# A change to a kernel

A Trainium2 kernel in Tile for eight cores. Each change is traced through the code before it is run; then its result is given, and at the end why.

## The inputs

From the reference program:

~~~python
D_MODEL = 1024
BATCH = 1
SEQ = 512
DEPTH = 2
CHUNK = 64
D_MIX = D_MODEL
D_CONV = D_MIX // 2
D_POOL = D_MIX - D_CONV
CONV_HEADS = 8
CONV_WIDTH = 31
POOL_WINDOWS = (2, 4, 8, 16)
N_POOL_GROUPS = len(POOL_WINDOWS)
POOL_GROUP = D_POOL // N_POOL_GROUPS
D_IN = 2 * D_CONV + D_POOL
PEER_HEADS = 8
N_KEYS = 128
N_EXPERTS = N_KEYS * N_KEYS
D_KEY = 256
D_HALF = D_KEY // 2
PEER_TOPK = 16
PEER_BLOCK = 128
EPS = 1e-6
kernel_name = "hybrid_conv_pool_peer_encoder"
_drawn_inputs = setup_float32
def setup_float32(seed: int = 0) -> dict:
    key = jax.random.key(0)
    ks = jax.random.split(key, 24)
    f32 = jnp.float32
    D = D_MODEL
    def nrm(k, shape, scale):
        return jax.random.normal(k, shape, f32) * scale
    return {
        "x": nrm(ks[0], (BATCH, SEQ, D), 1.0),
        "c": nrm(ks[1], (BATCH, D), 1.0),
        "w_ada": nrm(ks[2], (DEPTH, D, 6 * D), 0.5 * D ** -0.5),
        "b_ada": nrm(ks[3], (DEPTH, 6 * D), 0.02),
        "norm1_g": 1.0 + nrm(ks[4], (DEPTH, D), 0.05),
        "norm2_g": 1.0 + nrm(ks[5], (DEPTH, D), 0.05),
        "w_in": nrm(ks[6], (DEPTH, D, D_IN), D ** -0.5),
        "w_out": nrm(ks[7], (DEPTH, D_MIX, D), D_MIX ** -0.5),
        "conv_w": nrm(ks[8], (DEPTH, CONV_WIDTH, D_CONV), CONV_WIDTH ** -0.5),
        "conv_b": nrm(ks[9], (DEPTH, D_CONV), 0.02),
        "conv_ln_g": 1.0 + nrm(ks[10], (DEPTH, D_CONV), 0.05),
        "conv_ln_b": nrm(ks[11], (DEPTH, D_CONV), 0.02),
        "pool_w": nrm(ks[12], (DEPTH, N_POOL_GROUPS, POOL_GROUP, POOL_GROUP), POOL_GROUP ** -0.5),
        "pool_b": nrm(ks[13], (DEPTH, N_POOL_GROUPS, POOL_GROUP), 0.02),
        "pool_scale": 1.0 + nrm(ks[14], (DEPTH, D_POOL), 0.1),
        "peer_wq": nrm(ks[15], (DEPTH, D, PEER_HEADS * D_KEY), D ** -0.5),
        "peer_keys": nrm(ks[16], (DEPTH, PEER_HEADS, 2, N_KEYS, D_HALF), D_HALF ** -0.5),
        "peer_u": nrm(ks[17], (DEPTH, N_EXPERTS, D), D ** -0.5),
        "peer_v": nrm(ks[18], (DEPTH, N_EXPERTS, D), (PEER_HEADS * PEER_TOPK) ** -0.5),
        "final_g": 1.0 + nrm(ks[19], (D,), 0.05),
    }
def setup_float32(seed=0):
    import zlib
    import numpy as np
    out = dict(_drawn_inputs(seed))
    spreads = {}
    factors = {'norm1_g': 3.355,
     'norm2_g': 8.0,
     'conv_b': 8.0,
     'conv_ln_g': 5.498,
     'conv_ln_b': 8.0,
     'pool_b': 8.0,
     'peer_wq': 2.858,
     'peer_keys': 2.828,
     'peer_u': 3.158,
     'peer_v': 2.842}
    for name, (base, spread) in spreads.items():
        noise = np.random.default_rng([zlib.crc32(name.encode()), seed]).standard_normal(out[name].shape)
        drawn = base * np.exp(spread * noise) if base else spread * noise
        out[name] = __import__('jax').numpy.asarray(drawn.astype(out[name].dtype))
    for name, factor in factors.items():
        out[name] = (out[name] * factor).astype(out[name].dtype)
    return out
def setup_inputs():
    return {k: jnp.asarray(v).astype(jnp.bfloat16) for k, v in setup_float32(0).items()}
~~~

## The kernel

This version passes the check below. Lines that stand in the diff are not repeated here, as marked.

~~~python
import numpy as np
import concourse.bass as bass
from concourse import mybir
from concourse.kernels.custom_comms.mesh import tile_mesh_allgather_device, tile_mesh_alltoall_device
AF = mybir.ActivationFunctionType
ALU = mybir.AluOpType
AX = mybir.AxisListType
F32 = mybir.dt.float32
BF = mybir.dt.bfloat16
F16 = mybir.dt.float16
U32 = mybir.dt.uint32
I32 = mybir.dt.int32
GROUPS = [list(range(8))]
EPS = 1e-6
CORES = ("core_a", "core_b", "hbm")
def input_shard_spec():
    return {
        "x": (None, CORES, None),
        "w_ada": (None, None, CORES),
        "b_ada": (None, CORES),
        "conv_w": (None, None, CORES),
        "conv_b": (None, CORES),
        "pool_w": (None, ("core_a", "core_b"), None, "hbm"),
        "pool_b": (None, ("core_a", "core_b"), "hbm"),
        "pool_scale": (None, CORES),
        "peer_u": (None, CORES, None),
        "peer_v": (None, CORES, None),
    }
def _core_table():
    t = np.zeros((8, 128, 24), np.float32)
    for r in range(8):
        g = r // 2
        w = 2 << g
        t[r, :, 0:4] = [1.0, float(g >= 1), float(g >= 2), float(g >= 3)]
        t[r, :, 4] = 1.0 / w
        t[r, :, 8:24] = 1.0 / np.minimum(np.arange(16) + 1.0, float(w))
    return t.reshape(8 * 128, 24)
def kernel(tc, ins, outs):
    nc = tc.nc
    V, S, P, T = nc.vector, nc.scalar, nc.gpsimd, nc.tensor
    out = outs[0]
    with tc.sbuf_pool(name="sb", bufs=1) as sb, tc.psum_pool(name="ps", bufs=1) as ps:
        def st(shape, dt, name, tag=None, bufs=None):
            kw = {}
            if tag is not None:
                kw["tag"] = tag
            if bufs is not None:
                kw["bufs"] = bufs
            return sb.tile(shape, dt, name=name, **kw)
        def pt(shape, dt, name, tag, bufs):
            return ps.tile(shape, dt, name=name, tag=tag, bufs=bufs)
        def gather(o, i, pat="R p f -> S p R f"):
            tile_mesh_allgather_device(tc, o, i, pat, replica_groups=GROUPS)
        def a2a(o, i):
            tile_mesh_alltoall_device(tc, o, i, replica_groups=GROUPS)
# ... lines 56 to 78 stand in the diff
            for h in range(2):
                w = st([128, 4, 768], BF, f"wada{l}{h}", tag="u", bufs=3)
                pace(w[0:1, 0, 0:1], src)
# ... lines 82 to 87 stand in the diff
        P.iota(iotaf[:], pattern=[[1, 128]], base=0, channel_multiplier=-1, allow_small_or_imprecise_dtypes=True)
        idb = st([128, 128], BF, "idb")
        V.tensor_scalar(out=idb[:], in0=iotaf[:], scalar1=0.0, scalar2=None, op0=ALU.is_equal)
        idh = st([128, 128], F16, "idh")
        V.tensor_scalar(out=idh[:], in0=iotaf[:], scalar1=0.0, scalar2=None, op0=ALU.is_equal)
        id2 = st([128, 64], BF, "id2")
        V.tensor_tensor(out=id2[:], in0=idb[:, 0:64], in1=idb[:, 64:128], op=ALU.add)
        ones = st([128, 128], F32, "ones")
        V.memset(ones[:], 1.0 / 1024)
# ... lines 97 to 120 stand in the diff
        mods = {}
        def make_mod(l):
            mp = pt([128, 512], F32, f"mp{l}", "pM", 2)
            for cb in range(6):
                for k in range(8):
                    T.matmul(mp[:, 2 * cb:2 * cb + 2], lhsT=wada[l][k // 4][:, k % 4, 128 * cb:128 * cb + 128], rhs=condb[:, k, :], start=(k == 0), stop=(k == 7))
            mpc = st([128, 12], F32, f"mpc{l}")
            V.tensor_copy(out=mpc[:], in_=mp[:, 0:12])
# ... lines 129 to 143 stand in the diff
            w = {}
            w["wi"] = st([128, 8, 256], BF, f"wi{l}", tag="oh", bufs=3)
            src = ins["w_in"][l]
# ... lines 147 to 156 stand in the diff
            T.transpose(cps[:, 0:32], w["cw"][:], idb[0:32, 0:32])
            cwt = st([128, 32], BF, f"cwt{l}", tag="cwt", bufs=2)
            V.tensor_scalar(out=cwt[:], in0=cps[:, 0:32], scalar1=0.5, scalar2=None, op0=ALU.mult)
            dg = st([128, 31, 64], BF, f"dg{l}", tag="oh", bufs=3)
            P.tensor_tensor(out=dg[:], in0=id2[:].unsqueeze(1).broadcast_to([128, 31, 64]), in1=cwt[:, 0:31].unsqueeze(2).broadcast_to([128, 31, 64]), op=ALU.mult)
            w["dg"] = dg
            return w
        def load_wo(l, src=None):
            wo = st([128, 8, 1024], BF, f"wo{l}", tag="wo", bufs=1)
            pace(wo[0:1, 0, 0:1], src)
            pace(wo[64:65, 0, 0:1], src)
            nc.sync.dma_start(out=wo[0:64, :, :], in_=ins["w_out"][l, 0:512, :].rearrange("(r p) n -> p r n", p=64))
            nc.sync.dma_start(out=wo[64:128, :, :], in_=ins["w_out"][l, 512:1024, :].rearrange("(r p) n -> p r n", p=64))
            return wo
        def load_wq(l, src=None):
            ts = []
            for j in range(8):
                w = st([128, 2048], BF, f"wq{l}{j}", tag="wv", bufs=8)
                pace(w[0:1, 0:1], src)
                nc.sync.dma_start(out=w[:], in_=ins["peer_wq"][l, 128 * j:128 * j + 128, :])
                ts.append(w)
            return ts
        def load_v(l):
            ts = []
            for j in range(8):
                w = st([128, 2, 1024], BF, f"v{l}{j}", tag="wv", bufs=8)
                nc.sync.dma_start(out=w[:], in_=ins["peer_v"][l, 256 * j:256 * j + 256, :].rearrange("(q p) d -> p q d", p=128))
                ts.append(w)
            return ts
        uts = {0: [], 1: []}
        def load_u(l, j, src=None):
            w = st([128, 4, 1024], BF, f"u{l}{j}", tag="u", bufs=3)
# ... lines 189 to 204 stand in the diff
            nc.sync.dma_start(out=kn[:], in_=ins["peer_keys"][l].rearrange("h p k d -> k (h p) d"))
            kt = st([128, 16, 128], BF, f"kt{l}", tag="kt", bufs=1)
            for h in range(2):
                kp = pt([128, 1024], BF, f"kp{l}{h}", "pT", 1)
                for j in range(8):
                    T.transpose(kp[:, 128 * j:128 * j + 128], kn[:, 8 * h + j, :], idb[:])
                V.tensor_copy(out=kt[:, 8 * h:8 * h + 8, :].rearrange("p a b -> p (a b)"), in_=kp[:])
            return kt
        def rsqrt(v, name):
            n = v.shape[0]
            def f(nm, dt=F32):
                return st([n, 64], dt, f"{nm}{name}", tag=nm, bufs=1)
# ... lines 217 to 228 stand in the diff
            S.activation(sq[:], x[:], AF.Square)
            rp = pt([128, 512], F32, f"rp{name}", "pM", 2)
# ... lines 231 to 248 stand in the diff
            for nm, t in (("hi", hi), ("lo", lo)):
                g = st([128, 8, 512], F16, f"hg{nm}{l}", tag="r8", bufs=3)
# ... lines 251 to 262 stand in the diff
            V.scalar_tensor_tensor(out=u[:], in0=th[:], scalar=1.0, in1=zc[0:64, :], op0=ALU.add, op1=ALU.mult)
            V.tensor_copy(out=upad[0:64, 30:542], in_=u[:])
# ... lines 265 to 271 stand in the diff
            for t_ in (zp, sA, sB):
                P.memset(t_[:, 0:16], 0.0)
            S.activation(zp[:, 16:528], zq[:], AF.Copy)
            cur = zp
            for i, dst in enumerate((sA, sB, sA, sB)):
                sh = 1 << i
                V.scalar_tensor_tensor(out=dst[:, 16:528], in0=cur[:, 16 - sh:528 - sh], scalar=coret[:, i:i + 1], in1=cur[:, 16:528], op0=ALU.mult, op1=ALU.add)
                cur = dst
            pf = st([128, 512], F32, f"pf{l}", tag="m", bufs=6)
            V.scalar_tensor_tensor(out=pf[:], in0=cur[:, 16:528], scalar=coret[:, 4:5], in1=zp[:, 16:528], op0=ALU.mult, op1=ALU.subtract)
            V.tensor_tensor(out=pf[:, 0:16], in0=cur[:, 16:32], in1=coret[:, 8:24], op=ALU.mult)
            V.tensor_tensor(out=pf[:, 0:16], in0=pf[:, 0:16], in1=zp[:, 16:32], op=ALU.subtract)
            ph = st([128, 512], F16, f"ph{l}", tag="ph", bufs=2)
            V.tensor_copy(out=ph[:], in_=pf[:])
            pl = st([128, 512], F16, f"pl{l}", tag="ph", bufs=2)
            V.tensor_tensor(out=pl[:], in0=pf[:], in1=ph[:], op=ALU.subtract)
            pp = pt([128, 512], F32, f"pp{l}", "pV", 2)
            T.matmul(pp[64:128, :], lhsT=w["pw"][:], rhs=ph[:], start=True, stop=False)
            T.matmul(pp[64:128, :], lhsT=w["pw"][:], rhs=pl[:], start=False, stop=True)
            ys = st([128, 8, 64], F32, f"ys{l}", tag="ysm", bufs=1)
            S.activation(ys[0:64].rearrange("p a b -> p (a b)"), cv[:], AF.Identity, bias=vec[0:64, R_CB + l:R_CB + l + 1])
            ps2 = st([128, 2], F32, f"ps2{l}")
            V.tensor_scalar(out=ps2[64:128, 0:1], in0=vec[64:128, R_PS + l:R_PS + l + 1], scalar1=2.0, scalar2=None, op0=ALU.mult)
            V.tensor_scalar(out=ys[64:128].rearrange("p a b -> p (a b)"), in0=pp[64:128, :], scalar1=vec[64:128, R_PB + l:R_PB + l + 1], scalar2=ps2[64:128, 0:1], op0=ALU.add, op1=ALU.mult)
# ... lines 296 to 311 stand in the diff
            V.tensor_tensor(out=yc[:], in0=yc[:], in1=bc(vec[0:64, R_LB + 8 * l:R_LB + 8 * l + 8]), op=ALU.add)
            th2 = st([64, 8, 64], F32, f"th2{l}", tag="m", bufs=6)
            S.activation(th2[:], yc[:], AF.Tanh, scale=0.5)
            V.scalar_tensor_tensor(out=yr[0:64].rearrange("p a b -> p (a b)"), in0=th2[:].rearrange("p a b -> p (a b)"), scalar=1.0, in1=yc[:].rearrange("p a b -> p (a b)"), op0=ALU.add, op1=ALU.mult)
            yh = st([128, 8, 64], F16, f"yh{l}", tag="hi", bufs=1)
            V.tensor_copy(out=yh[:], in_=yr[:])
            yl = st([128, 8, 64], F16, f"yl{l}", tag="lo", bufs=1)
            V.tensor_tensor(out=yl[:], in0=yr[:], in1=yh[:], op=ALU.subtract)
            mx = pt([128, 512], F32, f"mx{l}", "pA", 2)
# ... lines 321 to 332 stand in the diff
            gather(hg[:], hi[:])
            on_h2(hg[0:1, 0, 0:1])
            qs = []
            for g in range(2):
                qp = pt([128, 512], F32, f"qp{l}{g}", "pM", 2)
                for j in range(8):
                    c0 = 128 * (8 * g + j)
                    for i, t in enumerate((hi, lo)):
                        for b in range(8):
                            T.matmul(qp[:, 64 * j:64 * j + 64], lhsT=wq[b][:, c0:c0 + 128], rhs=t[:, 64 * b:64 * b + 64], start=(i == 0 and b == 0), stop=(i == 1 and b == 7))
                qh = st([128, 8, 64], F16, f"qh{l}{g}", tag="qh", bufs=2)
                S.activation(qh[:].rearrange("p a b -> p (a b)"), qp[:], AF.Copy)
                ql = st([128, 8, 64], F16, f"ql{l}{g}", tag="ql", bufs=2)
                V.tensor_tensor(out=ql[:].rearrange("p a b -> p (a b)"), in0=qp[:], in1=qh[:].rearrange("p a b -> p (a b)"), op=ALU.subtract)
# ... lines 347 to 353 stand in the diff
                    for p in range(2):
# ... lines 355 to 360 stand in the diff
                    s2 = st([128, 128], F32, f"s2{l}{c}{r}", tag="s2", bufs=2)
                    V.max(out=tv[:, r, 0:8], in_=sp[:, r, :])
                    V.max_index(out=ti[:, r, 0:8], in_max=tv[:, r, 0:8], in_values=sp[:, r, :])
                    V.match_replace(out=s2[:], in_to_replace=tv[:, r, 0:8], in_values=sp[:, r, :], imm_value=-3.0e38)
                    V.max(out=tv[:, r, 8:16], in_=s2[:])
                    V.max_index(out=ti[:, r, 8:16], in_max=tv[:, r, 8:16], in_values=s2[:])
                tif = st([128, 4, 16], F16, f"tif{l}{c}", tag="tif", bufs=2)
                V.tensor_copy(out=tif[:], in_=ti[:])
                comb = st([128, 2, 16, 16], F32, f"cb{l}{c}", tag="cb", bufs=1)
                tvv = tv[:].rearrange("q (h p) k -> q h p k", p=2)
                for h2 in range(2):
                    V.tensor_tensor(out=comb[:, h2], in0=tv[:, 2 * h2, :].unsqueeze(2).broadcast_to([128, 16, 16]), in1=tv[:, 2 * h2 + 1, :].unsqueeze(1).broadcast_to([128, 16, 16]), op=ALU.add)
                bv = st([128, 2, 16], F32, f"bv{l}{c}", tag="bv", bufs=2)
                bj = st([128, 2, 16], U32, f"bj{l}{c}", tag="bj", bufs=2)
                for h2 in range(2):
                    cf = comb[:, h2].rearrange("q a b -> q (a b)")
                    c2 = st([128, 256], F32, f"c2{l}{c}{h2}", tag="c2", bufs=2)
                    V.max(out=bv[:, h2, 0:8], in_=cf)
                    V.max_index(out=bj[:, h2, 0:8], in_max=bv[:, h2, 0:8], in_values=cf)
                    V.match_replace(out=c2[:], in_to_replace=bv[:, h2, 0:8], in_values=cf, imm_value=-3.0e38)
                    V.max(out=bv[:, h2, 8:16], in_=c2[:])
                    V.max_index(out=bj[:, h2, 8:16], in_max=bv[:, h2, 8:16], in_values=c2[:])
# ... lines 383 to 391 stand in the diff
                abf = st([128, 2, 2, 16], F16, f"abf{l}{c}", tag="abf", bufs=2)
                V.tensor_copy(out=abf[:], in_=ab[:])
                pk = st([128, 3, 2, 16], F32, f"pk{l}{c}", tag="pk", bufs=2)
                for p in range(2):
                    e1 = st([128, 2, 16, 16], F16, f"e1{l}{c}{p}", tag="e1", bufs=2)
                    for h2 in range(2):
# ... lines 398 to 408 stand in the diff
                    def pb(j):
                        return pqh[:, j, 16 * h:16 * h + 16].unsqueeze(1).broadcast_to([128, 128, 16])
                    oh1 = st([128, 128, 16], F16, f"oh1{l}{c}{h}", tag="oh", bufs=3)
                    V.tensor_tensor(out=oh1[:], in0=iotae[:], in1=pb(0), op=ALU.is_equal)
                    V.tensor_tensor(out=oh1[:], in0=oh1[:], in1=pb(2), op=ALU.mult)
                    oh2 = st([128, 128, 16], F16, f"oh2{l}{c}{h}", tag="oh", bufs=3)
                    V.tensor_tensor(out=oh2[:], in0=iotae[:], in1=pb(1), op=ALU.is_equal)
                    for q in range(4):
# ... lines 417 to 423 stand in the diff
                a2a(g[:].rearrange("p r i t -> p r (i t)"), gs[:])
                return g
            aw = st([128, 16, 2, 8, 32], F16, f"aw{l}", tag="wo", bufs=1)
            def a_tile(e):
                ap = pt([128, 512], F32, f"ap{l}{e}", "pA", 2)
# ... lines 429 to 494 stand in the diff
        ob = st([128, 8, 64], BF, "ob", tag="hi", bufs=1)
        V.tensor_tensor(out=ob[:], in0=t[:], in1=bc(vec[:, R_FG:R_FG + 8]), op=ALU.mult)
        op = pt([128, 1024], BF, "op", "pT", 1)
        for b in range(8):
            h = b // 4
            T.transpose(op[64 * h:64 * h + 64, 128 * (b % 4):128 * (b % 4) + 128], ob[:, b, :], idb[:])
        os_ = st([128, 512], BF, "os_", tag="lo", bufs=1)
        V.tensor_copy(out=os_[:], in_=op[:, 0:512])
        og = st([128, 8, 512], BF, "og", tag="r8", bufs=3)
        gather(og[:], os_[:])
        for h in range(2):
            nc.sync.dma_start(out=out[0, :, 512 * h:512 * h + 512].rearrange("(r t) n -> t r n", t=64), in_=og[64 * h:64 * h + 64])
~~~

## The check

Each version is built for the chip and then run in the instruction-level simulator with its race detector on. The run must end, and the outputs must be finite and agree with the reference within bounds. A version can fail by a data race, a semaphore race, a deadlock, NaN or inf, wrong values, a read of memory that it has not written, or a refusal by the build. The simulator fills memory that was never written with NaN and refuses most reads of bytes that still belong to an earlier tile. Tile gives a tile its slot at its first write; tiles of one tag take their slots in the order in which the code first writes them, while other ready work may be reordered; a deadlock over slots is found when the kernel is built.

## Change 1, to the kernel above

~~~diff
--- before.py
+++ after.py
@@ -56,23 +56,22 @@
         def pace(tile_, src):
             if src is not None:
                 P.tensor_copy(out=tile_, in_=src)
+        def after(a, b):
+            info = mybir.DependencyInfo(mybir.DependencyClass.NoSync, mybir.DependencyReason.DATA)
+            tc.add_manual_dep(a.ins, b.ins.name, info, reason="order")
         table = nc.inline_tensor(_core_table())
         pid = nc.sync.partition_id()
+        rowa = st([64, 128], BF, "rowa")
         rows = st([128, 128], BF, "rows")
+        R_C, R_B, R_N1 = 0, 8, 32
+        R_N2, R_FG, R_LG, R_LB, R_CB, R_PB, R_PS = 0, 16, 32, 48, 64, 66, 68
+        V.memset(rowa[:], 0.0)
         V.memset(rows[:], 0.0)
-        R_N1, R_N2, R_FG, R_B, R_C, R_LG, R_LB, R_CB, R_PB, R_PS = 0, 16, 32, 40, 52, 60, 76, 92, 94, 96
         xin = st([64, 1024], BF, "xin", tag="m", bufs=6)
-        nc.sync.dma_start(out=rows[R_C:R_C + 8, :], in_=ins["c"].rearrange("o (b p) -> (o b) p", p=128))
-        nc.sync.dma_start(out=rows[R_B:R_B + 12, :], in_=ins["b_ada"].rearrange("l (b p) -> (l b) p", p=128))
-        nc.scalar.dma_start(out=rows[R_N1:R_N1 + 16, :], in_=ins["norm1_g"].rearrange("l (b p) -> (l b) p", p=128))
-        nc.scalar.dma_start(out=rows[R_N2:R_N2 + 16, :], in_=ins["norm2_g"].rearrange("l (b p) -> (l b) p", p=128))
-        nc.scalar.dma_start(out=rows[R_FG:R_FG + 8, :], in_=ins["final_g"].rearrange("(b p) -> b p", p=128))
-        nc.scalar.dma_start(out=rows[R_LG:R_LG + 16, 0:64], in_=ins["conv_ln_g"].rearrange("l (b p) -> (l b) p", p=64))
-        nc.scalar.dma_start(out=rows[R_LB:R_LB + 16, 0:64], in_=ins["conv_ln_b"].rearrange("l (b p) -> (l b) p", p=64))
-        nc.scalar.dma_start(out=rows[R_CB:R_CB + 2, 0:64], in_=ins["conv_b"][:, :])
-        nc.scalar.dma_start(out=rows[R_PB:R_PB + 2, 64:128], in_=ins["pool_b"].rearrange("l g p -> l (g p)"))
-        nc.scalar.dma_start(out=rows[R_PS:R_PS + 2, 64:128], in_=ins["pool_scale"][:, :])
-        nc.sync.dma_start(out=xin[:], in_=ins["x"][0])
+        nc.sync.dma_start(out=rowa[R_C:R_C + 8, :], in_=ins["c"].rearrange("o (b p) -> (o b) p", p=128))
+        nc.scalar.dma_start(out=xin[:], in_=ins["x"][0])
+        nc.sync.dma_start(out=rowa[R_B:R_B + 12, :], in_=ins["b_ada"].rearrange("l (b p) -> (l b) p", p=128))
+        nc.scalar.dma_start(out=rowa[R_N1:R_N1 + 16, :], in_=ins["norm1_g"].rearrange("l (b p) -> (l b) p", p=128))
         wada = {}
         def load_wada(l, src=None):
             wada[l] = []
@@ -82,6 +81,19 @@
                 nc.sync.dma_start(out=w[:], in_=ins["w_ada"][l, 512 * h:512 * h + 512, :].rearrange("(k p) n -> p k n", p=128))
                 wada[l].append(w)
         load_wada(0)
+        cws = {}
+        for l in range(2):
+            cws[l] = st([32, 128], BF, f"cw{l}")
+            V.memset(cws[l][:], 0.0)
+            nc.scalar.dma_start(out=cws[l][0:31, 0:64], in_=ins["conv_w"][l])
+            nc.scalar.dma_start(out=cws[l][0:31, 64:128], in_=ins["conv_w"][l])
+        nc.scalar.dma_start(out=rows[R_N2:R_N2 + 16, :], in_=ins["norm2_g"].rearrange("l (b p) -> (l b) p", p=128))
+        nc.scalar.dma_start(out=rows[R_FG:R_FG + 8, :], in_=ins["final_g"].rearrange("(b p) -> b p", p=128))
+        nc.scalar.dma_start(out=rows[R_LG:R_LG + 16, 0:64], in_=ins["conv_ln_g"].rearrange("l (b p) -> (l b) p", p=64))
+        nc.scalar.dma_start(out=rows[R_LB:R_LB + 16, 0:64], in_=ins["conv_ln_b"].rearrange("l (b p) -> (l b) p", p=64))
+        nc.scalar.dma_start(out=rows[R_CB:R_CB + 2, 0:64], in_=ins["conv_b"][:, :])
+        nc.scalar.dma_start(out=rows[R_PB:R_PB + 2, 64:128], in_=ins["pool_b"].rearrange("l g p -> l (g p)"))
+        nc.scalar.dma_start(out=rows[R_PS:R_PS + 2, 64:128], in_=ins["pool_scale"][:, :])
         coret = st([128, 24], F32, "coret")
         nc.sync.dma_start(out=coret[:], in_=table[bass.ds(pid * 128, 128), :])
         iotaf = st([128, 128], F32, "iotaf", tag="m", bufs=6)
@@ -97,24 +109,28 @@
         ones5 = st([64, 64], F32, "ones5")
         V.memset(ones5[:], 1.0 / 512)
         iotae = st([128, 128, 16], F16, "iotae")
-        P.iota(iotae[:], pattern=[[1, 128], [0, 16]], base=0, channel_multiplier=0, allow_small_or_imprecise_dtypes=True)
         iotak = st([128, 16, 16], F16, "iotak")
         P.iota(iotak[:], pattern=[[1, 16], [0, 16]], base=0, channel_multiplier=0, allow_small_or_imprecise_dtypes=True)
         upad = st([128, 542], F16, "upad")
         V.memset(upad[:, 0:30], 0.0)
-        vps = pt([128, 1024], BF, "vps", "pT", 1)
-        T.transpose(vps[:, 0:128], rows[:], idb[:])
-        vec = st([128, 128], F32, "vec")
-        V.tensor_copy(out=vec[:], in_=vps[:, 0:128])
         xps = pt([128, 1024], BF, "xps", "pT", 1)
         for b in range(8):
             T.transpose(xps[:, 64 * b:64 * b + 64], xin[:, 128 * b:128 * b + 128], idb[0:64, 0:64])
         xT = st([128, 8, 64], F32, "xT0", tag="x", bufs=3)
         V.tensor_copy(out=xT[:].rearrange("p a b -> p (a b)"), in_=xps[:, 0:512])
+        vps = pt([128, 512], BF, "vps", "pG", 1)
+        T.transpose(vps[:, 0:64], rowa[:], idb[0:64, 0:64])
+        veca = st([128, 64], F32, "veca")
+        V.tensor_copy(out=veca[:], in_=vps[:, 0:64])
+        vec = st([128, 128], F32, "vec")
+        def late_vecs():
+            vp2 = pt([128, 512], BF, "vp2", "pG", 1)
+            T.transpose(vp2[:, 0:128], rows[:], idb[:])
+            V.tensor_copy(out=vec[:], in_=vp2[:, 0:128])
         cth = st([128, 8], F32, "cth")
-        S.activation(cth[:], vec[:, R_C:R_C + 8], AF.Tanh, scale=0.5)
+        S.activation(cth[:], veca[:, R_C:R_C + 8], AF.Tanh, scale=0.5)
         cond = st([128, 8], F32, "cond")
-        V.scalar_tensor_tensor(out=cond[:], in0=cth[:], scalar=1.0, in1=vec[:, R_C:R_C + 8], op0=ALU.add, op1=ALU.mult)
+        V.scalar_tensor_tensor(out=cond[:], in0=cth[:], scalar=1.0, in1=veca[:, R_C:R_C + 8], op0=ALU.add, op1=ALU.mult)
         condb = st([128, 8, 2], F16, "condb")
         V.tensor_copy(out=condb[:, :, 0], in_=cond[:])
         V.tensor_tensor(out=condb[:, :, 1], in0=cond[:], in1=condb[:, :, 0], op=ALU.subtract)
@@ -129,15 +145,20 @@
             m6 = st([128, 6], F32, f"m6{l}")
             mv = mpc[:].rearrange("p (a b) -> p a b", b=2)
             V.tensor_tensor(out=m6[:], in0=mv[:, :, 0], in1=mv[:, :, 1], op=ALU.add)
-            V.scalar_tensor_tensor(out=m6[:], in0=m6[:], scalar=0.5, in1=vec[:, R_B + 6 * l:R_B + 6 * l + 6], op0=ALU.mult, op1=ALU.add)
+            V.scalar_tensor_tensor(out=m6[:], in0=m6[:], scalar=0.5, in1=veca[:, R_B + 6 * l:R_B + 6 * l + 6], op0=ALU.mult, op1=ALU.add)
             mg = st([128, 8, 6], F32, f"mg{l}")
             gather(mg[:], m6[:])
-            m = st([128, 48], F32, f"mod{l}")
-            V.tensor_copy(out=m[:], in_=mg[:].rearrange("p a b -> p (a b)"))
-            V.scalar_tensor_tensor(out=m[:, 8:16], in0=m[:, 8:16], scalar=1.0, in1=vec[:, R_N1 + 8 * l:R_N1 + 8 * l + 8], op0=ALU.add, op1=ALU.mult)
-            V.scalar_tensor_tensor(out=m[:, 32:40], in0=m[:, 32:40], scalar=1.0, in1=vec[:, R_N2 + 8 * l:R_N2 + 8 * l + 8], op0=ALU.add, op1=ALU.mult)
-            V.tensor_scalar(out=m[:, 16:24], in0=m[:, 16:24], scalar1=0.5, scalar2=None, op0=ALU.mult)
-            mods[l] = m
+            mods[l] = m = st([128, 48], F32, f"mod{l}")
+            src = mg[:].rearrange("p a b -> p (a b)")
+            V.scalar_tensor_tensor(out=m[:, 8:16], in0=src[:, 8:16], scalar=1.0, in1=veca[:, R_N1 + 8 * l:R_N1 + 8 * l + 8], op0=ALU.add, op1=ALU.mult)
+            V.tensor_copy(out=m[:, 0:8], in_=src[:, 0:8])
+            return src
+        def finish_mod(l, src):
+            m = mods[l]
+            V.tensor_copy(out=m[:, 24:32], in_=src[:, 24:32])
+            V.tensor_copy(out=m[:, 40:48], in_=src[:, 40:48])
+            V.scalar_tensor_tensor(out=m[:, 32:40], in0=src[:, 32:40], scalar=1.0, in1=vec[:, R_N2 + 8 * l:R_N2 + 8 * l + 8], op0=ALU.add, op1=ALU.mult)
+            V.tensor_scalar(out=m[:, 16:24], in0=src[:, 16:24], scalar1=0.5, scalar2=None, op0=ALU.mult)
         def bc(ap):
             return ap.unsqueeze(2).broadcast_to([ap.shape[0], ap.shape[1], 64])
         def load_mix(l):
@@ -147,10 +168,7 @@
             nc.sync.dma_start(out=w["wi"][:, :, 0:64], in_=src[:, bass.ds(pid * 64, 64)].rearrange("(k p) n -> p k n", p=128))
             nc.sync.dma_start(out=w["wi"][:, :, 64:128], in_=src[:, bass.ds(pid * 64 + 512, 64)].rearrange("(k p) n -> p k n", p=128))
             nc.sync.dma_start(out=w["wi"][:, :, 128:256], in_=src[:, bass.ds((pid // 2) * 128 + 1024, 128)].rearrange("(k p) n -> p k n", p=128))
-            w["cw"] = st([32, 128], BF, f"cw{l}", tag="cw", bufs=2)
-            P.memset(w["cw"][:], 0.0)
-            nc.sync.dma_start(out=w["cw"][0:31, 0:64], in_=ins["conv_w"][l])
-            nc.sync.dma_start(out=w["cw"][0:31, 64:128], in_=ins["conv_w"][l])
+            w["cw"] = cws[l]
             w["pw"] = st([128, 64], BF, f"pw{l}", tag="pw", bufs=2)
             nc.sync.dma_start(out=w["pw"][:], in_=ins["pool_w"][l, 0])
             cps = pt([128, 1024], BF, f"cps{l}", "pT", 1)
@@ -189,16 +207,19 @@
             pace(w[0:1, 0, 0:1], src)
             nc.sync.dma_start(out=w[:], in_=ins["peer_u"][l, 512 * j:512 * j + 512, :].rearrange("(q p) d -> p q d", p=128))
             return w
-        def flip_u(l, w):
+        def flip_u(l, w, behind=None, dve=True):
             for q in range(4):
                 e = len(uts[l])
-                tp = pt([128, 1024], BF, f"tp{l}{e}", "pT", 1)
+                tp = pt([128, 1024], BF, f"tp{l}{e}", "pT", 1) if q % 2 == 0 else pt([128, 1024], BF, f"tp{l}{e}", "pG", 1)
                 for b in range(8):
-                    T.transpose(tp[:, 128 * b:128 * b + 128], w[:, q, 128 * b:128 * b + 128], idb[:])
+                    i = T.transpose(tp[:, 128 * b:128 * b + 128], w[:, q, 128 * b:128 * b + 128], idb[:])
+                    if behind is not None:
+                        after(i, behind)
                 uT = st([128, 8, 128], BF, f"uT{l}{e}", tag="uT", bufs=16)
-                eng = S.copy if e % 2 == 0 else V.tensor_copy
+                eng = V.tensor_copy if dve and e % 2 == 1 else S.copy
                 eng(out=uT[:].rearrange("p a b -> p (a b)"), in_=tp[:])
                 uts[l].append(uT)
+            return i
         def load_keys(l, src=None):
             kn = st([128, 16, 128], BF, f"kn{l}", tag="s8", bufs=1)
             pace(kn[0:1, 0, 0:1], src)
@@ -217,12 +238,12 @@
             ve, ih, y, vh, t1 = f("rs_v"), f("rs_i", I32), f("rs_y"), f("rs_h"), f("rs_t")
             V.tensor_scalar(out=ve[:], in0=v, scalar1=EPS, scalar2=None, op0=ALU.add)
             V.tensor_scalar(out=ih[:], in0=ve[:].bitcast(I32), scalar1=1, scalar2=None, op0=ALU.logical_shift_right)
-            V.tensor_scalar(out=y[:].bitcast(I32), in0=ih[:], scalar1=-1.0, scalar2=float(0x5F3759DF), op0=ALU.mult, op1=ALU.add)
+            V.tensor_scalar(out=y[:].bitcast(I32), in0=ih[:], scalar1=-1.0, scalar2=float(0x5F376908), op0=ALU.mult, op1=ALU.add)
             V.tensor_scalar(out=vh[:], in0=ve[:], scalar1=-0.5, scalar2=None, op0=ALU.mult)
-            for _ in range(3):
+            for k in (1.50087896, 1.50000057):
                 V.tensor_tensor(out=t1[:], in0=y[:], in1=y[:], op=ALU.mult)
                 V.tensor_tensor(out=t1[:], in0=t1[:], in1=vh[:], op=ALU.mult)
-                V.scalar_tensor_tensor(out=y[:], in0=t1[:], scalar=1.5, in1=y[:], op0=ALU.add, op1=ALU.mult)
+                V.scalar_tensor_tensor(out=y[:], in0=t1[:], scalar=k, in1=y[:], op0=ALU.add, op1=ALU.mult)
             return y
         def rms_rstd(x, name):
             sq = st([128, 8, 64], F32, f"sq{name}", tag="m", bufs=6)
@@ -231,18 +252,21 @@
             for b in range(8):
                 T.matmul(rp[:, 0:64], lhsT=ones[:], rhs=sq[:, b, :], start=(b == 0), stop=(b == 7))
             return rsqrt(rp[:, 0:64], name)
+        last = {}
         def norm_mod(x, a, b, name):
+            xa = st([128, 8, 64], F32, f"xa{name}", tag="m", bufs=6)
+            V.tensor_tensor(out=xa[:], in0=x[:], in1=bc(a), op=ALU.mult)
             rs = rms_rstd(x, name)
             t = st([128, 8, 64], F32, f"t{name}", tag="m", bufs=6)
-            V.tensor_tensor(out=t[:], in0=x[:], in1=rs[:].unsqueeze(1).broadcast_to([128, 8, 64]), op=ALU.mult)
-            V.tensor_tensor(out=t[:], in0=t[:], in1=bc(a), op=ALU.mult)
+            V.tensor_tensor(out=t[:], in0=xa[:], in1=rs[:].unsqueeze(1).broadcast_to([128, 8, 64]), op=ALU.mult)
+            hi = st([128, 512], F16, f"hi{name}", tag="hi", bufs=1)
+            hv = hi[:].rearrange("p (a b) -> p a b", b=64)
+            V.tensor_tensor(out=hv, in0=t[:], in1=bc(b), op=ALU.add)
             V.tensor_tensor(out=t[:], in0=t[:], in1=bc(b), op=ALU.add)
-            hi = st([128, 512], F16, f"hi{name}", tag="hi", bufs=1)
-            V.tensor_copy(out=hi[:], in_=t[:].rearrange("p a b -> p (a b)"))
             lo = st([128, 512], F16, f"lo{name}", tag="lo", bufs=1)
-            V.tensor_tensor(out=lo[:], in0=t[:].rearrange("p a b -> p (a b)"), in1=hi[:], op=ALU.subtract)
+            last[name] = V.tensor_tensor(out=lo[:], in0=t[:].rearrange("p a b -> p (a b)"), in1=hi[:], op=ALU.subtract)
             return hi, lo
-        def mixer(l, x, w, on_lo, on_yr):
+        def mixer(l, x, w, on_lo, on_wait, on_yr, on_conv, on_var):
             m = mods[l]
             hi, lo = norm_mod(x, m[:, 8:16], m[:, 0:8], f"a{l}")
             hg = []
@@ -251,12 +275,15 @@
                 gather(g[:], t[:])
                 hg.append(g)
             wo = on_lo(hg[1][0:1, 0, 0:1])
+            held = on_wait(last[f"a{l}"])
             zc = pt([128, 512], F32, f"zc{l}", "pA", 2)
             zq = pt([128, 512], F32, f"zq{l}", "pA", 2)
-            for z, c0 in ((zc, 0), (zq, 128)):
-                for i, g in enumerate(hg):
+            for i, g in enumerate(hg):
+                for z, c0 in ((zc, 0), (zq, 128)):
                     for b in range(8):
-                        T.matmul(z[:], lhsT=w["wi"][:, b, c0:c0 + 128], rhs=g[:, :, 64 * b:64 * b + 64], start=(i == 0 and b == 0), stop=(i == 1 and b == 7))
+                        j = T.matmul(z[:], lhsT=w["wi"][:, b, c0:c0 + 128], rhs=g[:, :, 64 * b:64 * b + 64], start=(i == 0 and b == 0), stop=(i == 1 and b == 7))
+                        if held is not None:
+                            after(j, held)
             th = st([64, 512], F32, f"th{l}", tag="m", bufs=6)
             S.activation(th[:], zc[64:128, :], AF.Tanh, scale=0.5)
             u = st([64, 512], F32, f"uu{l}", tag="m", bufs=6)
@@ -265,7 +292,7 @@
             V.tensor_tensor(out=upad[64:128, 30:542], in0=u[:], in1=upad[0:64, 30:542], op=ALU.subtract)
             cv = pt([64, 512], F32, f"cv{l}", "pV", 2)
             for k in range(31):
-                T.matmul(cv[:], lhsT=w["dg"][:, k, :], rhs=upad[:, k:k + 512], start=(k == 0), stop=(k == 30))
+                cvi = T.matmul(cv[:], lhsT=w["dg"][:, k, :], rhs=upad[:, k:k + 512], start=(k == 0), stop=(k == 30))
             zp = st([128, 528], F32, f"zp{l}", tag="m", bufs=6)
             sA = st([128, 528], F32, f"sA{l}", tag="m", bufs=6)
             sB = st([128, 528], F32, f"sB{l}", tag="m", bufs=6)
@@ -296,16 +323,20 @@
             yr = st([128, 8, 64], F32, f"yr{l}", tag="yrm", bufs=1)
             a2a(yr[:], ys[:])
             on_yr(yr[0:1, 0, 0:1])
+            held = on_conv(cvi)
             mu = pt([128, 512], F32, f"mu{l}", "pM", 2)
             for b in range(8):
-                T.matmul(mu[0:64, 0:64], lhsT=ones5[:], rhs=yr[0:64, b, :], start=(b == 0), stop=(b == 7))
+                mi = T.matmul(mu[0:64, 0:64], lhsT=ones5[:], rhs=yr[0:64, b, :], start=(b == 0), stop=(b == 7))
+            if held is not None:
+                after(mi, held)
             yc = st([64, 8, 64], F32, f"yc{l}", tag="m", bufs=6)
             V.tensor_tensor(out=yc[:], in0=yr[0:64], in1=mu[0:64, 0:64].unsqueeze(1).broadcast_to([64, 8, 64]), op=ALU.subtract)
             sq = st([64, 8, 64], F32, f"ysq{l}", tag="m", bufs=6)
             S.activation(sq[:], yc[:], AF.Square)
             va = pt([128, 512], F32, f"va{l}", "pM", 2)
             for b in range(8):
-                T.matmul(va[0:64, 0:64], lhsT=ones5[:], rhs=sq[:, b, :], start=(b == 0), stop=(b == 7))
+                vi = T.matmul(va[0:64, 0:64], lhsT=ones5[:], rhs=sq[:, b, :], start=(b == 0), stop=(b == 7))
+            held = on_var(vi)
             rs = rsqrt(va[0:64, 0:64], f"l{l}")
             V.tensor_tensor(out=yc[:], in0=yc[:], in1=bc(vec[0:64, R_LG + 8 * l:R_LG + 8 * l + 8]), op=ALU.mult)
             V.tensor_tensor(out=yc[:], in0=yc[:], in1=rs[:].unsqueeze(1).broadcast_to([64, 8, 64]), op=ALU.mult)
@@ -321,12 +352,14 @@
             for b in range(8):
                 for i, t in enumerate((yh, yl)):
                     for r in range(8):
-                        T.matmul(mx[:, 64 * b:64 * b + 64], lhsT=wo[:, r, 128 * b:128 * b + 128], rhs=t[:, r, :], start=(i == 0 and r == 0), stop=(i == 1 and r == 7))
+                        j = T.matmul(mx[:, 64 * b:64 * b + 64], lhsT=wo[:, r, 128 * b:128 * b + 128], rhs=t[:, r, :], start=(i == 0 and r == 0), stop=(i == 1 and r == 7))
+                        if held is not None:
+                            after(j, held)
             xn = st([128, 8, 64], F32, f"x1{l}", tag="x", bufs=3)
             V.tensor_tensor(out=xn[:], in0=mx[:].rearrange("p (a b) -> p a b", b=64), in1=bc(m[:, 16:24]), op=ALU.mult)
             V.tensor_tensor(out=xn[:], in0=xn[:], in1=x[:], op=ALU.add)
             return xn
-        def peer(l, x, wq, kt, on_h2, on_g0, on_g1):
+        def peer(l, x, wq, kt, on_h2, on_g0, on_g1, on_v):
             m = mods[l]
             hi, lo = norm_mod(x, m[:, 32:40], m[:, 24:32], f"b{l}")
             hg = st([128, 8, 512], F16, f"h2g{l}", tag="r8", bufs=3)
@@ -347,7 +380,8 @@
                 qs.append((qh, ql))
             vt = load_v(l)
             gr = []
-            def scores(c):
+            sps = []
+            for c in range(2):
                 sp = pt([128, 4, 128], F32, f"sp{l}{c}", "pM", 2)
                 for h in range(8):
                     hq, h2 = h % 4, h // 4
@@ -355,6 +389,9 @@
                         hp = 2 * h + p
                         for i in range(2):
                             T.matmul(sp[32 * hq:32 * hq + 32, 2 * h2 + p, :], lhsT=qs[hp // 8][i][:, hp % 8, 32 * c:32 * c + 32], rhs=kt[:, hp, :], start=(i == 0), stop=(i == 1), tile_position=(0, 32 * hq))
+                sps.append(sp)
+            def select(c):
+                sp = sps[c]
                 tv = st([128, 4, 16], F32, f"tv{l}{c}", tag="tv", bufs=2)
                 ti = st([128, 4, 16], U32, f"ti{l}{c}", tag="ti", bufs=2)
                 for r in range(4):
@@ -383,9 +420,6 @@
                 sm = st([128, 2, 16], F32, f"sm{l}{c}", tag="sm", bufs=2)
                 V.tensor_tensor(out=sm[:], in0=bv[:], in1=bv[:, :, 0:1].broadcast_to([128, 2, 16]), op=ALU.subtract)
                 S.activation(sm[:], sm[:], AF.Exp)
-                ss = st([128, 2], F32, f"ss{l}{c}", tag="ss", bufs=2)
-                V.tensor_reduce(out=ss[:], in_=sm[:], axis=AX.X, op=ALU.add)
-                V.reciprocal(out=ss[:], in_=ss[:])
                 ab = st([128, 2, 2, 16], U32, f"ab{l}{c}", tag="ab", bufs=2)
                 V.tensor_scalar(out=ab[:, 0], in0=bj[:], scalar1=4, scalar2=None, op0=ALU.logical_shift_right)
                 V.tensor_scalar(out=ab[:, 1], in0=bj[:], scalar1=15, scalar2=None, op0=ALU.bitwise_and)
@@ -398,11 +432,16 @@
                         V.tensor_tensor(out=e1[:, h2], in0=abf[:, p, h2].unsqueeze(1).broadcast_to([128, 16, 16]), in1=iotak[:], op=ALU.is_equal)
                         V.tensor_tensor(out=e1[:, h2], in0=e1[:, h2], in1=tif[:, 2 * h2 + p, :].unsqueeze(2).broadcast_to([128, 16, 16]), op=ALU.mult)
                         V.tensor_reduce(out=pk[:, p, h2, :], in_=e1[:, h2].rearrange("q a k -> q k a"), axis=AX.X, op=ALU.add)
+                ss = st([128, 2], F32, f"ss{l}{c}", tag="ss", bufs=2)
+                V.tensor_reduce(out=ss[:], in_=sm[:], axis=AX.X, op=ALU.add)
+                V.reciprocal(out=ss[:], in_=ss[:])
                 V.tensor_tensor(out=pk[:, 2], in0=sm[:], in1=ss[:].unsqueeze(2).broadcast_to([128, 2, 16]), op=ALU.mult)
                 pq = st([128, 3, 32], F32, f"pq{l}{c}", tag="pq", bufs=2)
                 V.transpose(pq[:].rearrange("q a b -> q (a b)"), pk[:].rearrange("q a b c -> q (a b c)"))
                 pqh = st([128, 3, 32], F16, f"pqh{l}{c}", tag="pqh", bufs=2)
                 V.tensor_copy(out=pqh[:], in_=pq[:])
+                return pqh
+            def build(c, pqh):
                 gs = st([128, 8, 512], F16, f"gs{l}{c}", tag="s8", bufs=1)
                 gv = gs[:].rearrange("p r (i t) -> p (r i) t", t=32)
                 for h in range(2):
@@ -417,7 +456,7 @@
                         gp = pt([128, 4, 128], F32, f"gp{l}{c}{h}{q}", "pG", 1)
                         for t in range(4):
                             T.matmul(gp[:, t, :], lhsT=oh2[:, :, 4 * q + t], rhs=oh1[:, :, 4 * q + t], start=True, stop=True)
-                        eng = V.tensor_copy if q % 2 == 0 else S.copy
+                        eng = S.copy
                         t0 = 16 * h + 4 * q
                         eng(out=gv[:, :, t0:t0 + 4].rearrange("p i t -> p t i"), in_=gp[:])
                 g = st([128, 8, 16, 32], F16, f"gr{l}{c}", tag="r8", bufs=3)
@@ -429,66 +468,79 @@
                 for b in range(8):
                     T.matmul(ap[:], lhsT=uts[l][e][:, b, :], rhs=hg[:, :, 64 * b:64 * b + 64], start=(b == 0), stop=(b == 7))
                 S.activation(aw[:, e].rearrange("p c r t -> p r c t"), ap[:].rearrange("p (r c t) -> p r c t", r=8, c=2), AF.Gelu)
-            gr = [scores(c) for c in range(2)]
-            for e in range(16):
-                a_tile(e)
-            on_g0(gr[0][0:1, 0, 0, 0:1])
-            on_g1(gr[1][0:1, 0, 0, 0:1])
             xn = st([128, 8, 64], F32, f"x2{l}", tag="x", bufs=3)
-            for c in range(2):
+            def weigh(c, g):
                 for e in range(16):
-                    V.tensor_tensor(out=aw[:, e, c], in0=aw[:, e, c], in1=gr[c][:, :, e, :], op=ALU.mult)
+                    V.tensor_tensor(out=aw[:, e, c], in0=aw[:, e, c], in1=g[:, :, e, :], op=ALU.mult)
+            def values(c):
                 ysd = st([128, 8, 256], F16, f"ysd{l}{c}", tag="s8", bufs=1)
                 for b in range(8):
                     yp = pt([128, 512], F32, f"yp{l}{c}{b}", "pV", 2)
                     for e in range(16):
-                        T.matmul(yp[:, 0:256], lhsT=vt[e // 2][:, e % 2, 128 * b:128 * b + 128], rhs=aw[:, e, c], start=(e == 0), stop=(e == 15))
+                        last["v"] = T.matmul(yp[:, 0:256], lhsT=vt[e // 2][:, e % 2, 128 * b:128 * b + 128], rhs=aw[:, e, c], start=(e == 0), stop=(e == 15))
                     eng = V.tensor_copy if b % 2 == 0 else S.copy
                     eng(out=ysd[:, :, 32 * b:32 * b + 32], in_=yp[:, 0:256].rearrange("p (r t) -> p r t", t=32))
                 yrv = st([128, 8, 256], F16, f"yrv{l}{c}", tag="r8", bufs=3)
                 a2a(yrv[:], ysd[:])
+                return yrv
+            def finish(c, yrv):
                 yt = pt([128, 512], F32, f"yt{l}{c}", "pM", 2)
                 for r in range(8):
                     T.matmul(yt[:, 0:256], lhsT=idh[:], rhs=yrv[:, r, :], start=(r == 0), stop=(r == 7))
                 xc = xn[:, :, 32 * c:32 * c + 32]
                 V.tensor_tensor(out=xc, in0=yt[:, 0:256].rearrange("p (a b) -> p a b", b=32), in1=m[:, 40:48].unsqueeze(2).broadcast_to([128, 8, 32]), op=ALU.mult)
                 V.tensor_tensor(out=xc, in0=xc, in1=x[:, :, 32 * c:32 * c + 32], op=ALU.add)
+            g0 = build(0, select(0))
+            for e in range(16):
+                a_tile(e)
+            p1 = select(1)
+            on_g0(g0[0:1, 0, 0, 0:1])
+            weigh(0, g0)
+            g1 = build(1, p1)
+            on_g1(g1[0:1, 0, 0, 0:1])
+            y0 = values(0)
+            weigh(1, g1)
+            y1 = values(1)
+            finish(0, y0)
+            on_v(last["v"])
+            finish(1, y1)
             return xn
-        make_mod(0)
         mixw = load_mix(0)
-        kt = load_keys(0)
-        ld = {}
-        flip_u(0, load_u(0, 0))
+        mg0 = make_mod(0)
+        P.iota(iotae[:], pattern=[[1, 128], [0, 16]], base=0, channel_multiplier=0, allow_small_or_imprecise_dtypes=True)
+        ld = {"u0": load_u(0, 0, mg0[0:1, 0:1])}
+        def none(*a):
+            return None
         def on_lo0(src):
-            ld["wo"] = load_wo(0, src)
-            flip_u(0, load_u(0, 1, src))
-            return ld["wo"]
+            late_vecs()
+            finish_mod(0, mg0)
+            ld["u1"] = load_u(0, 1, src)
+            ld["u2"] = load_u(0, 2, src)
+            return load_wo(0, src)
         def on_yr0(src):
             ld["wq"] = load_wq(0, src)
-        x1 = mixer(0, xT, mixw, on_lo0, on_yr0)
+            ld["u3"] = load_u(0, 3, src)
+            ld["kt"] = load_keys(0, src)
+        x1 = mixer(0, xT, mixw, on_lo0, lambda i: flip_u(0, ld["u0"], i), on_yr0, lambda i: flip_u(0, ld["u1"], i), lambda i: flip_u(0, ld["u2"], i))
         def on_h20(src):
-            flip_u(0, load_u(0, 2, src))
-            flip_u(0, load_u(0, 3, src))
+            pass
         def on_g00(src):
             load_wada(1, src)
+            ld["mg"] = make_mod(1)
+            finish_mod(1, ld["mg"])
+        def on_g10(src):
             ld["mix"] = load_mix(1)
-            ld["kt"] = load_keys(1, src)
-            make_mod(1)
-        def on_g10(src):
             ld["u"] = [load_u(1, j, src) for j in range(3)]
-        x2 = peer(0, x1, ld["wq"], kt, on_h20, on_g00, on_g10)
-        for j in range(3):
-            flip_u(1, ld["u"][j])
+        uq = uts[0]
+        x2 = peer(0, x1, ld["wq"], ld["kt"], lambda src: flip_u(0, ld["u3"], last["b0"]), on_g00, on_g10, lambda i: flip_u(1, ld["u"][0], i))
         def on_lo1(src):
-            ld["wo"] = load_wo(1, src)
-            flip_u(1, load_u(1, 3, src))
-            return ld["wo"]
+            ld["u3"] = load_u(1, 3, src)
+            return load_wo(1, src)
         def on_yr1(src):
             ld["wq"] = load_wq(1, src)
-        x3 = mixer(1, x2, ld["mix"], on_lo1, on_yr1)
-        def none(src):
-            pass
-        x4 = peer(1, x3, ld["wq"], ld["kt"], none, none, none)
+            ld["kt"] = load_keys(1, src)
+        x3 = mixer(1, x2, ld["mix"], on_lo1, lambda i: flip_u(1, ld["u"][1], i), on_yr1, lambda i: flip_u(1, ld["u"][2], i), lambda i: flip_u(1, ld["u3"], i))
+        x4 = peer(1, x3, ld["wq"], ld["kt"], none, none, none, none)
         rs = rms_rstd(x4, "f")
         t = st([128, 8, 64], F32, "tf", tag="m", bufs=6)
         V.tensor_tensor(out=t[:], in0=x4[:], in1=rs[:].unsqueeze(1).broadcast_to([128, 8, 64]), op=ALU.mult)
~~~

### Trace

1. Hunks, in order.
- Setup: adds `after` (NoSync edge); splits `rows` into `rowa` [64,128] and `rows`, new offsets; `xin` to the scalar queue.
- `cw0`, `cw1` loaded early.
- `iotae` moved later; `vps`, `vp2` on PSUM tag `pG`; new `veca`; `vec` written in `late_vecs`.
- `make_mod` split; `finish_mod` writes `m[:,16:48]`.
- `load_mix` takes `cws[l]`.
- `flip_u` alternates `pT` and `pG`, adds edges.
- `rsqrt`: new constant, two iterations.
- `norm_mod`: new `xa` (tag `m`), `hi` written by the add.
- `mixer`: `zc`/`zq` interleaved, three hooks, edges on `zc`, `zq`, `mu`, `mx`.
- `peer`: both `sp` first; `select`, `build`, `weigh`, `values`, `finish` reordered; `ss` moved; `gp` evacuated by `S.copy` only.
- Driver: loads and flips moved; tags `u`, `uT`, `s8`, `kt`, `oh`, `wo`, `r8`.

2. Do the row ranges overlap? `rowa`: c 0-7, b_ada 8-19, norm1 32-47, all under 64. `rows`: norm2 0-15, final 16-23, ln_g 32-47, ln_b 48-63, conv_b 64-65, pool_b 66-67, pool_scale 68-69. They are disjoint, and both tiles are memset before their transposes. `R_C`, `R_B`, `R_N1` are read from `veca`, highest column 32+8+8=48 of 64. `R_N2` is read from `vec`. The `rowa` transpose maps [64,128] to `vps[:, 0:64]` with a 64×64 identity, a consistent shape.

3. Is `vec` read before it is written? `late_vecs()` is the first line of `on_lo0`. Before it run `load_mix(0)`, `make_mod(0)` and `norm_mod` a0, whose printed lines use `veca` and `m[:,0:16]` only. `finish_mod(0, mg0)` follows `late_vecs()`. `m` is covered by 8:16, 0:8, 24:32, 40:48, 32:40, 16:24: all 48 columns. `m[:,16:24]` is first read at the end of `mixer`. For layer 1 both halves run in `on_g00`. `iotae` is written before any `build`; `ss` still follows the Exp on `sm` and precedes `pk[:, 2]`.

4. PSUM space. pM 2, pT 1, pA 2, pV 2, pG 1 make 8 banks. New `pG` tiles: `vps` 512×2=1024 B, `tp` 1024×2=2048 B, against `gp` 4×128×4=2048 B. The tag stays at one bank.

5. Can interleaving `zc` and `zq` spoil an accumulation? The Trainium skill, PSUM — Partial Sum Buffer, states that a first matmul clears written-bits only in the bank holding its output, and that a narrow transpose clears its own bank's bits likewise. Order: zc i=0 (start at b=0), zq i=0 (start), zc i=1, zq i=1. They are two live `pA` tiles, so two banks; the start of `zq` leaves the bits of `zc` set. In `mu` only b=7 carries the edge, so transposes may fall between b=6 and b=7, but they write `pT` and `pG`, never `pM`.

6. Direction of `after(a, b)`. It passes `a` as the from end and `b` as the to end; an edge runs from the instruction that waits to the one waited for, so `a` follows `b`. Every use has `b` earlier in the code: `last["a0"]`, then flip, then `zc`; `cvi`, flip, `mi`; `vi`, flip, `mx`; `last["b0"]`, flip; `last["v"]`, flip. No edge points forward. Three flips hang TensorE work on a VectorE instruction (`last["a0"]`, `last["a1"]`, `last["b0"]`). These edges carry no data; whether the builder accepts them across engines the Trainium skill does not say.

7. Tag `u`, 3 slots. wada00, wada01, u00 fill it. u01 and u02 take the wada slots, freed by the `mp0` matmuls. u03 (`on_yr0`) takes the slot of u00, flipped in `on_wait`, earlier. wada10, wada11 come after all four flips. u10 takes the third slot; u11, u12 wait for `make_mod(1)`, already coded in `on_g00`. u13 (`on_lo1`) takes the slot of u10, flipped in `on_v`. Each allocation waits only on earlier code.

8. Tag `uT`, 16 slots. Layer 0 appends u0, u1, u2, u3 in that order: e=0..3, 4..7, 8..11, 12..15, before `a_tile`. Layer 1 appends u[0] in `on_v`, then u[1], u[2], u3 in the mixer. The first of these follows all 16 `a_tile` calls of layer 0, which free the slots. Expert order matches `512 * j`.

9. Tags `pT` and `pG`, one slot each. `pT`: xps, cps0, tp e=0,2, kp00, kp01, tp e=4,6, and so on. The flip of u1 therefore waits for kp01, which needs `kn0`, paced on `yr`. `yr` depends on `cv` and `pp`, not on that flip or on `mu`: a delay without a cycle. `pG`: vps, vp2, odd tp up to e=15, the 16 `gp`, then layer 1's tp. Each tile has its reader coded straight after it.

10. Remaining tags.
- `pM` (2): qp0, qp1, sp0, sp1, mp1, yt0, yt1. sp0 waits for the `ql` read of qp0; mp1 for `select(0)`. Both are earlier.
- `r8` (3): h2g, g0, g1, yrv0, yrv1. h2g is freed by `a_tile(15)`, g0 by `weigh(0)`, so yrv1 has a slot while yrv0 awaits `finish(0)`.
- `s8` (1): kn, gs0, gs1, ysd0, ysd1, each consumed before the next is coded.
- `oh` (3): wi1 and dg1 come in `on_g10`, after the last oh pair of `build(1)`.
- `kt`, `wo` (1 each): kt1 comes in `on_yr1`, long after sp of layer 0; `aw` follows `mx`.
- `m` (6): xa, sq, t are live together, plus at most xin and iotaf.
- `pqh` (2): `p1` is held across `weigh(0)` in its own slot.

11. Data order in `peer`. `weigh(0, g0)` follows all 16 Gelu writes of `aw`; `values(c)` follows `weigh(c)`; `finish` fills both 32-column halves of `xn`. `S.copy` reads PSUM and writes SBUF, which ScalarE may do. `pace` with `mg0[0:1, 0:1]` is an SBUF read, legal on GpSimd. The bodies of `tile_mesh_allgather_device` and `tile_mesh_alltoall_device`, which `gather` and `a2a` call, are left out.

12. Numerics. `rsqrt` at v=1: bits 0x3F800000 halve to 0x1FC00000; 0x5F376908 minus that is 0x3F776908, y=0.96645. First step: 0.96645×(1.500879−0.467008)=0.99918. Second: 0.99918×(1.5000006−0.499180)=0.9999996. The error is near 1e-6, under the hi/lo fp16 split error scale. `hi` is fp16(t+b), read before `t` is updated in place (a tracked write-after-read), and `lo` is the remainder against that same `hi`.

13. Weighing. No slot cycle, unwritten read, bank clash or numeric fault follows from the printed lines. The riskiest new access is `vec[:, R_N2 + 8 * l:...]` in `finish_mod`, closed by `late_vecs()` standing before it in `on_lo0`. What remains open is the builder's handling of the cross-engine NoSync edges and the unseen collective code. The version is expected to pass.

Verdict before the run: it passes the check (chance of passing: 70 in 100).

### Result

The version passed the check.

## Why change 1 passed

A near version deadlocked:

~~~text
concourse.bass_interp.DeadlockException: Deadlock detected!
Tile oh2010_1709 (needed by I-1710, InstTensorTensor from kernel.py::454) is waiting for a slot of tag 'oh' of pool 'sb' (bufs=3); all of that tag's slots are held by dg1_1619, oh1010_1706, wi1_1609.
Tile yp002_1817 (needed by I-1818, InstMatmult from kernel.py::480) is waiting for a slot of tag 'pV' of pool 'ps' (bufs=2); all of that tag's slots are held by yp000_1781, yp001_1799.
If the tiles on a line above must be live at the same time, raise bufs= for their tag or give some of them another tag.
[cut]
~~~

From that version to this one:

~~~diff
--- before.py
+++ after.py
@@ -527,8 +527,8 @@
         def on_g00(src):
             load_wada(1, src)
-            ld["mix"] = load_mix(1)
             ld["mg"] = make_mod(1)
             finish_mod(1, ld["mg"])
         def on_g10(src):
+            ld["mix"] = load_mix(1)
             ld["u"] = [load_u(1, j, src) for j in range(3)]
         uq = uts[0]
~~~

The tightest place is tag `oh` (`bufs=3`), shared by `wi`, `dg`, `oh1` and `oh2`. The check states that tiles of one tag are first written in code order; Tile also keeps a tile in its slot until its last reader. Each `gp` matmul reads `lhsT=oh2[...]` and `rhs=oh1[...]`, so `build` needs two slots at once. `wi1` and `dg1` are released only in the layer 1 mixer, which needs `x2` and so `build(1, p1)`.

The change moves `on_g0` between the two builds. Before it, `gr = [scores(c) for c in range(2)]` stood ahead of `on_g0`, which protected `load_mix(1)` there. Now `ld["mix"] = load_mix(1)` stands in `on_g10`, called after `g1 = build(1, p1)`, so all eight `oh1`/`oh2` tiles of the layer come first.

The near version kept that line in `on_g00`. Its message matches: `wi1_1609` and `dg1_1619` hold two slots, `oh1010_1706` the third, and `oh2010_1709` needs a fourth, while `oh1010` is freed only by matmuls that also read `oh2010`. The `pV` line is likely downstream: `yp000` and `yp001` are evacuated into `ysd`, whose single `s8` slot comes after that of the unfinished `gs` of c=1. The pass is a simulator result; a chip was not run.

The trace in hindsight. Step 10 decided it: "wi1 and dg1 come in `on_g10`, after the last oh pair of `build(1)`". Step 13 ranked the `vec` read as riskiest; tag `oh` was the tighter place. Two phrases are false. Step 10 says "xa, sq, t are live together", but `t` is first written from `rs`, which needs the `rp` matmuls, the last readers of `sq`; the overcount is harmless. The other is in step 12: "under the hi/lo fp16 split error scale". The split keeps about 22 bits, 2.4e-7, and the error at v=1 is 4.4e-7, above it; the bf16 output makes that harmless. Only v=1 was tested. Step 6 guessed the direction of `after`; reversed, `last["a0"]`, the flip and `zc` would form a cycle, so the pass supports it, and the builder accepted the cross-engine edges. Step 11 left the helpers that `gather` and `a2a` call unseen; they ran clean in the simulator.

To carry over. When a change moves a prefetch or reorders the stages around it, list in code order the tiles of each tag the prefetch uses, and count long-held tiles plus tiles that one instruction reads together against `bufs`.
